# A change to a kernel

A Trainium2 kernel in Tile for eight cores. Each change is traced through the code before it is run; then its result is given, and at the end why.

## The inputs

From the reference program:

~~~python
D_MODEL = 1024
BATCH = 1
SEQ = 512
DEPTH = 1
GRID_W = 64
CTX_LEN = 256
HEAD_DIM = 64
NA_WIDTH = D_MODEL // 2
NA_HEADS = NA_WIDTH // HEAD_DIM
NA_ROWS = 8
NA_COLS = 16
CONV_CH = D_MODEL // 4
CONV_K = 3
FOURIER_WIDTH = D_MODEL - NA_WIDTH - CONV_CH
FOURIER_GROUPS = 4
FOURIER_GROUP_DIM = FOURIER_WIDTH // FOURIER_GROUPS
IN_WIDTH = 3 * NA_WIDTH + 3 * CONV_CH + FOURIER_WIDTH
N_EXPERTS = 16
CAPACITY_FACTOR = 2
EXPERT_HIDDEN = 256 * (-(-8 * D_MODEL // (3 * 256)))
N_MOD = 6
RMS_EPS = 1e-6
NEG_INF = -1e30
kernel_name = 'hybrid_na_conv_fourier_ec_block'
_drawn_inputs = setup_float32
def setup_float32(seed: int = 0) -> dict:
    key = jax.random.key(0)
    ks = jax.random.split(key, 20)
    d = D_MODEL
    nrm = lambda k, shape, s: jax.random.normal(k, shape, jnp.float32) * s
    return {
        'x': nrm(ks[0], (BATCH, SEQ, d), 1.0),
        'c': nrm(ks[1], (BATCH, d), 1.0),
        'ctx': nrm(ks[2], (BATCH, CTX_LEN, d), 1.0),
        'c_ctx': nrm(ks[3], (d,), 1.0),
        'w_mod': nrm(ks[4], (DEPTH, d, N_MOD * d), 0.5 * d ** -0.5),
        'b_mod': nrm(ks[5], (DEPTH, N_MOD * d), 0.02),
        'g_pre_mix': 1.0 + nrm(ks[6], (DEPTH, d), 0.05),
        'g_post_mix': 1.0 + nrm(ks[7], (DEPTH, d), 0.05),
        'g_pre_ffn': 1.0 + nrm(ks[8], (DEPTH, d), 0.05),
        'g_post_ffn': 1.0 + nrm(ks[9], (DEPTH, d), 0.05),
        'w_in': nrm(ks[10], (DEPTH, d, IN_WIDTH), d ** -0.5),
        'rpb': nrm(ks[11], (DEPTH, NA_HEADS, 2 * NA_ROWS - 1, 2 * NA_COLS - 1), 0.1),
        'conv_w': nrm(ks[12], (DEPTH, CONV_K, CONV_CH), CONV_K ** -0.5),
        'g_mix_out': 1.0 + nrm(ks[13], (DEPTH, d), 0.05),
        'w_out': nrm(ks[14], (DEPTH, d, d), d ** -0.5),
        'w_router': nrm(ks[15], (DEPTH, d, N_EXPERTS), d ** -0.5),
        'w_gate': nrm(ks[16], (DEPTH, N_EXPERTS, d, EXPERT_HIDDEN), d ** -0.5),
        'w_up': nrm(ks[17], (DEPTH, N_EXPERTS, d, EXPERT_HIDDEN), d ** -0.5),
        'w_down': nrm(ks[18], (DEPTH, N_EXPERTS, EXPERT_HIDDEN, d), EXPERT_HIDDEN ** -0.5),
    }
def setup_float32(seed=0):
    import zlib
    import numpy as np
    out = dict(_drawn_inputs(seed))
    spreads = {}
    factors = {'g_post_ffn': 3.803, 'rpb': 2.994}
    for name, (base, spread) in spreads.items():
        noise = np.random.default_rng([zlib.crc32(name.encode()), seed]).standard_normal(out[name].shape)
        drawn = base * np.exp(spread * noise) if base else spread * noise
        out[name] = jnp.asarray(drawn.astype(out[name].dtype))
    for name, factor in factors.items():
        out[name] = (out[name] * factor).astype(out[name].dtype)
    return out
def setup_inputs():
    return {k: jnp.asarray(v).astype(jnp.bfloat16) for k, v in setup_float32(0).items()}
~~~

## The kernel

This version passes the check below. Parts that the changes do not touch are left out, as marked.

~~~python
import numpy as np
import concourse.bass as bass
from concourse import mybir
BF = mybir.dt.bfloat16
F32 = mybir.dt.float32
ALU = mybir.AluOpType
ACTF = mybir.ActivationFunctionType
AX = mybir.AxisListType
EPS = 1e-6
TINY = 1e-37
def input_shard_spec():
    a = ("core_a", "core_b", "hbm")
# ... lines 13 to 20 left out
def _constants():
    p = np.arange(128)
# ... lines 23 to 29 stand in the diff
    s = 1.0 / np.sqrt(32768.0)
    dft = np.stack(
        [np.concatenate([np.cos(a2)[:, h * 32:(h + 1) * 32], np.sin(a2)[:, h * 32:(h + 1) * 32]], axis=1) * s for h in range(2)]
    ).astype(np.float32)
    cl = p // 8
    j = np.arange(32)
    ckr = j - 8
    mask = np.zeros((128, 3, 32, 8), np.float32)
    for v, c0 in enumerate((0, 16, 48)):
        cq = c0 + cl
        cs = np.clip(cq - 8, 0, 48)
        ck = c0 + ckr
        ok = (ck[None, :] >= cs[:, None]) & (ck[None, :] < cs[:, None] + 16) & (ck[None, :] >= 0) & (ck[None, :] < 64)
        mask[:, v] = np.where(ok, 0.0, -1e30)[:, :, None]
    r = p % 8
# ... lines 45 to 61 stand in the diff
        return ap.to_broadcast(shape)
# ... lines 63 to 86 stand in the diff
        END = 99
        idf = al("idf", [128, 128], F32, 0, END)
        idb = al("idb", [128, 128], BF, 0, END)
        ones = al("ones", [128, 128], F32, 0, END)
        gmat = al("gmat", [128, 128], F32, 0, 6)
        epsc = al("epsc", [128, 1], F32, 0, END)
        dmy = al("dmy", [128, 1], F32, 0, END)
        io64 = al("io64", [64, 64], F32, 0, END)
        vec = al("vec", [128, 104], F32, 0, 6)
        vecc = al("vecc", [128, 16], F32, 0, 6)
        modall = al("modall", [128, 8, 12], F32, 0, 6)
        YR = al("YR", [128, 8, 64], F32, 0, 6)
        G1 = al("G1", [128, 8], F32, 0, END)
        A2 = al("A2", [128, 8], F32, 0, END)
        SH2 = al("SH2", [128, 8], F32, 0, END)
# ... lines 102 to 158 stand in the diff
        stream = [cfd]
        def wdma(out, in_):
            d = SP.dma_start(out=out, in_=in_)
            if len(stream) >= 3:
                tc.add_manual_dep(
                    d.ins, stream[-3].ins.name,
                    mybir.DependencyInfo(mybir.DependencyClass.Sync, mybir.DependencyReason.DATA),
# ... lines 166 to 184 stand in the diff
            dv = ins["w_down"][0, e].rearrange("(t p) d -> p t d", p=128)
# ... lines 186 to 208 stand in the diff
        V.memset(epsc[:], EPS)
        V.memset(ones[:], 1.0 / 1024)
        V.memset(gmat[:], 0.0)
# ... lines 212 to 217 stand in the diff
        V.tensor_copy(vecc[:], pvt[:])
        ex = al("ex", [128, 16], F32, 0, 0)
        A.activation(ex[:], vecc[:], ACTF.Exp, scale=-1.0)
# ... lines 221 to 226 left out
        V.tensor_copy(s4[:, :, 0:2], sv)
        V.tensor_tensor(s4[:, :, 2:4], sv, s4[:, :, 0:2], ALU.subtract)
# ... lines 229 to 238 stand in the diff
            if cl == 0:
# ... lines 240 to 248 stand in the diff
                T.matmul(pm[:, b, :], wmod[:, k, b * 128:(b + 1) * 128], s4[:, k, :], start=(k == 0), stop=(k == 7))
        pms = al("pms", [128, 6, 4], F32, 0, 0)
        V.tensor_copy(pms[:], pm[:])
        modl = al("modl", [128, 6, 2], F32, 0, 1)
        V.tensor_tensor(modl[:], pms[:, :, 0:2], pms[:, :, 2:4], ALU.add)
        Y = al("Y", [128, 512], F32, 3, 5)
        with tc.collective(replica_groups=groups, shared_outs=[modall[:], YR[:]], sems=2) as cc:
# ... lines 256 to 326 stand in the diff
                n = c1 - c0
                pp = ps((128, 256 if which else 512))
                hi, lo, src = (wch, wcl, cT) if which else (wh, wl, xT)
                o0 = 0 if which else c0
                for k in range(8):
# ... lines 332 to 354 stand in the diff
            project(3)
            V.tensor_tensor(tD[:], pg[3][:], R[:, 512:768], ALU.mult)
            V.tensor_scalar(kcT[:], tD[0:64, :], bias[0:64, 3:4], None, ALU.add)
            A.activation(vcT[:], tD[64:128, :], ACTF.Identity, bias=bias[64:128, 3:4])
            project(1)
            V.tensor_tensor(tB[:], pg[1][:], R[:, 0:512], ALU.mult)
            V.tensor_scalar(vT[:, 64:576], tB[0:64, :], bias[0:64, 1:2], None, ALU.add)
# ... lines 362 to 367 stand in the diff
                T.matmul(p_[:, 0:256], qT[:, b * 128:(b + 1) * 128], kT[:, b * 128:b * 128 + 256], start=True, stop=False)
                T.matmul(p_[:, 0:256], idb[:], BB[:, (0, 1, 1, 2)[b], :], start=False, stop=True)
                T.matmul(p_[:, 256:512], qT[:, b * 128:(b + 1) * 128], kcT[:], start=True, stop=True)
                pS.append(p_)
            project(2)
            pv = ps((128, 7, 64))
            for jx in range(5):
# ... lines 375 to 393 stand in the diff
            pd = ps((128, 4, 64))
            for a in range(4):
                T.matmul(pd[:, a, :], fT[:, a * 128:(a + 1) * 128], dfts[:], start=True, stop=True)
            pna = ps((64, 512), acc=True)
# ... lines 398 to 405 stand in the diff
                for c, vi in enumerate((b, b + 1, 5, 6)):
                    T.matmul(pna[:, b * 128:(b + 1) * 128], vk[:, vi, :], sT[:, c * 128:(c + 1) * 128], start=(c == 0), stop=(c == 3))
            sTs = [attend(0), attend(1)]
            values(0, sTs[0])
            sTs.append(attend(2))
# ... lines 411 to 442 stand in the diff
            V.tensor_tensor(
                Y[64:96, :].rearrange("p (c r) -> p c r", r=8), bgS[:].rearrange("p (c r) -> p c r", r=8),
                zc[:].rearrange("p (r c) -> p c r", r=8), ALU.mult)
            pf = ps((32, 4, 128))
            for t2 in range(4):
                T.matmul(pf[:, t2, :], ab[:, t2, 0:32], cfs[:, t2 * 128:(t2 + 1) * 128], start=True, stop=False)
                T.matmul(pf[:, t2, :], ab[:, t2, 32:64], cfs[:, 512 + t2 * 128:512 + (t2 + 1) * 128], start=False, stop=True)
            A.copy(
                Y[96:128, :].rearrange("p (l t r) -> p t l r", t=4, r=8),
# ... lines 452 to 458 stand in the diff
        AF = al("AF", [64, 8, 2], F32, 5, 7)
        with tc.collective(replica_groups=groups, shared_outs=[AF[:], HG[:]], sems=2) as cc:
            V.tensor_tensor(G1[:], mod[:, 16:24, 0], gpost, ALU.mult)
# ... lines 462 to 468 stand in the diff
            shr = al("shr", [64, 16], F32, 5, 5)
            V.tensor_copy(shr[:], pc[:])
# ... lines 471 to 474 left out
            yhl = al("yhl", [128, 2, 8, 64], BF, 5, 5)
# ... lines 476 to 485 left out
            A.activation(sq[:], YR[:], ACTF.Square)
            V.tensor_tensor(yn[:], YR[:], od(gmx), ALU.mult)
            rstd(gmat)
# ... lines 489 to 499 stand in the diff
            V.tensor_tensor(x1[:], x1[:], ot(rg[:]), ALU.mult)
            V.tensor_tensor(x1[:], x1[:], xm[:], ALU.add)
            A.activation(sq[:], x1[:], ACTF.Square)
# ... lines 503 to 509 left out
            T.matmul(pq1[:], sr[:], ones[:, 0:1], start=True, stop=True)
            pq = ps((128, 64))
            T.matmul(pq[:], ones[:], sr[:], start=True, stop=True)
# ... lines 513 to 519 stand in the diff
            lm = al("lm", [64, 1], F32, 5, 5)
            V.tensor_reduce(lm[:], lg[:], AX.X, ALU.max, negate=True)
            aff = al("aff", [64, 16], F32, 5, 6)
            ls = al("ls", [64, 1], F32, 5, 5)
# ... lines 524 to 527 left out
            inc = cc.remote_dma_broadcast_einops(AF[:], aff[:], remote_sem=cc.sems[0], rearrange="R p (S e) -> S p R e")
            cc.wait_inc(cc.sems[0], inc, acquire=[AF[:]])
            V.tensor_tensor(h2[:], h2[:], ot(rg[:]), ALU.mult)
            h2b = al("h2b", [128, 8, 64], BF, 5, 5)
            V.tensor_tensor(h2b[:], h2[:], od(SH2[:]), ALU.add)
            ph = ps((64, 1024), BF)
            for d in range(8):
# ... lines 535 to 556 stand in the diff
            pa = ps()
# ... lines 558 to 568 left out
            S = al("S", [64, 8, 2, 64], BF, 6, 6)
# ... lines 570 to 574 left out
            for q in range(2):
                px = ps((128, 4, 128))
                for dd in range(4):
                    d = 4 * q + dd
                    for r in range(8):
                        T.matmul(px[:, dd, :], HG[:, r, d * 128:(d + 1) * 128], S[:, r, :, :].rearrange("p e s -> p (e s)"), start=(r == 0), stop=(r == 7))
                (A.copy if q else V.tensor_copy)(xsT[:, 4 * q:4 * q + 4, :], px[:])
            Sg = al("Sg", [64, 8, 2, 64], BF, 6, 7)
# ... lines 583 to 589 stand in the diff
        hidr = [al(f"hq{i}", [128, 2, 64], BF, 7, END) for i in range(2)]
        oT = al("oT", [128, 8, 64], BF, 7, END)
        oS = al("oS", [128, 1024], BF, 7, END)
        sgT = al("sgT", [128, 512], BF, 7, END)
        x1t = al("x1t", [64, 1024], F32, 7, END)
        g2t = al("g2t", [64, 1024], F32, 7, END)
# ... lines 596 to 607 left out
        def token_rows(q):
            p1 = ps((64, 512))
            p2 = ps((64, 512))
            for dd in range(4):
                d = 4 * q + dd
                T.transpose(p1[:, dd * 128:(dd + 1) * 128], x1[:, d, :], idf[:])
# ... lines 614 to 620 stand in the diff
                for f in range(2):
                    for d in range(8):
                        T.matmul(pD0[:, d, :], t[:, f, d * 128:(d + 1) * 128], hid[:, f, :], start=(ci == 0 and f == 0 and d == 0), stop=(ci == NC - 1 and f == 1 and d == 7))
            hid = gate_up(0, 0)
            for ci in range(NC):
# ... lines 626 to 628 left out
                if ci == 2:
# ... lines 630 to 633 left out
                    inc = cc.remote_dma_broadcast_einops(SGm[:], sgT[:], remote_sem=cc.sems[0], rearrange="R p (S t) -> S p R t")
                    cc.wait_inc(cc.sems[0], inc, acquire=[SGm[:]])
# ... lines 636 to 641 left out
            for cb in range(4):
                inc = cc.remote_dma_broadcast_einops(
                    OG[cb][0:64], oS[0:64, cb * 256:cb * 256 + 256], remote_sem=cc.sems[1 + cb], repeat="R p f -> S p R f")
                cc.wait_inc(cc.sems[1 + cb], inc, acquire=[OG[cb][0:64]])
            for ci in range(1, NC):
# ... lines 647 to 678 stand in the diff
~~~

## The check

Each version is built for the chip and then run in the instruction-level simulator with its race detector on. The run must end, and the outputs must be finite and agree with the reference within bounds. A version can fail by a data race, a semaphore race, a deadlock, NaN or inf, wrong values, a read of memory that it has not written, or a refusal by the build. The simulator fills memory that was never written with NaN and refuses most reads of bytes that still belong to an earlier tile. Tile gives a tile its slot at its first write; tiles of one tag take their slots in the order in which the code first writes them, while other ready work may be reordered; a deadlock over slots is found when the kernel is built.

## Change 1, to the kernel above

~~~diff
--- before.py
+++ after.py
@@ -23,7 +23,6 @@
     t2, ul, ur = np.meshgrid(np.arange(4), np.arange(16), np.arange(8), indexing="ij")
     t = (4 * (ur * 16 + ul) + t2).reshape(-1)
     ang = 2 * np.pi * ((p[:, None] * t[None, :]) % 512) / 512
-    onehot = (p[:, None] // 8 == np.arange(16)[None, :]).astype(np.float32)
     cf = np.concatenate([np.cos(ang), -np.sin(ang)], axis=1).astype(np.float32)
     c = np.arange(64)
     a2 = 2 * np.pi * ((c[:, None] * c[None, :]) % 64) / 64
@@ -45,17 +44,16 @@
     ohr = np.zeros((15, 8, 128), np.float32)
     for rk in range(8):
         ohr[rk - r + 7, rk, p] = 1.0
-    return cf, dft, mask.reshape(128, 768), ohr.reshape(15, 1024), onehot
+    return cf, dft, mask.reshape(128, 768), ohr.reshape(15, 1024)
 def kernel(tc, ins, outs):
     import ml_dtypes
     nc = tc.nc
     V, A, T, G, SP = nc.vector, nc.scalar, nc.tensor, nc.gpsimd, nc.sync
-    cf, dft, mask, ohr, onehot = _constants()
+    cf, dft, mask, ohr = _constants()
     cf_d = nc.inline_tensor(cf, name="cf_const")
     dft_d = nc.inline_tensor(dft, name="dft_const")
     mask_d = nc.inline_tensor(mask.astype(ml_dtypes.bfloat16), name="mask_const")
     ohr_d = nc.inline_tensor(ohr.astype(ml_dtypes.bfloat16), name="ohr_const")
-    onh_d = nc.inline_tensor(onehot, name="onh_const")
     pid = nc.partition_id()
     groups = [list(range(8))]
     def bc(ap, shape):
@@ -63,24 +61,24 @@
     from contextlib import ExitStack
     es = ExitStack()
     with es:
-        ARENA = 68 * 1024
-        NS = 33
+        ARENA = 54 * 1024
+        NS = 37
         RING = es.enter_context(tc.sbuf_pool(name="ring", bufs=1))
         AR = es.enter_context(tc.sbuf_pool(name="arena", bufs=1))
         PS = es.enter_context(tc.psum_pool(name="ps", bufs=1))
-        placed = []
-        named = []
-        def al(name, shape, dt, a, b):
+        placed = {False: [], True: []}
+        def al(name, shape, dt, a, b, top=False):
             size = int(np.prod(shape[1:])) * (4 if dt == F32 else 2)
             size = -(-size // 32) * 32
             off = 0
-            for o, s in sorted((o, s) for o, s, pa, pb in placed if not (pb < a or b < pa)):
+            for o, s in sorted((o, s) for o, s, pa, pb in placed[top] if not (pb < a or b < pa)):
                 if o - off >= size:
                     break
                 off = max(off, o + s)
-            assert off + size <= ARENA, (name, off + size, [(n_, o_, s_) for n_, o_, s_, pa, pb in named if not (pb < a or b < pa)])
-            placed.append((off, size, a, b))
-            named.append((name, off, size, a, b))
+            assert off + size <= (NS * 4096 if top else ARENA), (name, off + size)
+            placed[top].append((off, size, a, b))
+            if top:
+                return RING.tile(list(shape), dt, name=name, tag=name, offset=NS * 4096 - off - size)
             return AR.tile(list(shape), dt, name=name, tag=name, offset=off)
         def ps(shape=(128, 512), dt=F32, acc=False):
             return PS.tile(list(shape), dt, name="ps", tag="acc" if acc else "ps", bufs=1 if acc else 7)
@@ -102,57 +100,45 @@
         G2 = al("G2", [128, 8], F32, 0, END)
         x1 = al("x1", [128, 8, 64], F32, 0, END)
         wrf = al("wrf", [128, 8, 16], F32, 0, 6)
-        vst0 = al("vst0", [16, 128], BF, 0, 0)
-        vst1 = al("vst1", [91, 128], BF, 0, 0)
-        wmod = al("wmod", [128, 8, 768], BF, 0, 0)
-        rpbs = al("rpbs", [15, 31], BF, 0, 0)
-        ohrs = al("ohrs", [15, 8, 128], BF, 0, 0)
+        vst0 = al("vst0", [16, 128], BF, 0, 0, top=True)
+        vstA = al("vstA", [56, 128], BF, 0, 0, top=True)
+        vstB = al("vstB", [35, 128], BF, 0, 3)
+        wmod = al("wmod", [128, 8, 768], BF, 0, 0, top=True)
+        rpbs = al("rpbs", [15, 31], BF, 0, 0, top=True)
+        ohrs = al("ohrs", [15, 8, 128], BF, 0, 0, top=True)
         onh = al("onh", [128, 16], F32, 0, 0)
-        msk = al("msk", [128, 3, 256], BF, 0, 0)
-        xr = al("xr", [128, 6, 1024], BF, 0, 1)
-        w = al("w", [128, 8, 352], BF, 0, 2)
+        msk = al("msk", [128, 3, 256], BF, 0, 2, top=True)
+        xr = al("xr", [128, 6, 1024], BF, 0, 2, top=True)
+        w = al("w", [128, 8, 352], BF, 0, 2, top=True)
         cfs = al("cfs", [128, 1024], F32, 0, 4)
         dfts = al("dfts", [64, 64], F32, 0, 4)
         wrb = al("wrb", [128, 8, 16], BF, 0, 4)
-        G.memset(vst1[:], 0.0)
+        V.memset(vstB[:], 0.0)
         rows = lambda src: src.rearrange("(t p) -> t p", p=128)
+        wmv = ins["w_mod"][0].rearrange("(t p) f -> p t f", p=128)
+        A.dma_start(out=wmod[:], in_=wmv)
         SP.dma_start(out=vst0[0:8, :], in_=rows(ins["c"][0]))
         SP.dma_start(out=vst0[8:16, :], in_=rows(ins["c_ctx"]))
         SP.dma_start(out=rpbs[:], in_=ins["rpb"][0, 0])
         SP.dma_start(out=ohrs[:], in_=ohr_d[:, :].rearrange("d (k p) -> d k p", k=8))
-        SP.dma_start(out=onh[:], in_=onh_d[:, :])
+        A.dma_start(out=xr[:, 0:4, :], in_=ins["x"][0].rearrange("(i p) d -> p i d", p=128))
+        A.dma_start(out=xr[:, 4:6, :], in_=ins["ctx"][0].rearrange("(i p) d -> p i d", p=128))
+        SP.dma_start(out=vstA[0:48, :], in_=rows(ins["b_mod"][0]))
+        SP.dma_start(out=vstA[48:56, :], in_=rows(ins["g_pre_mix"][0]))
+        win = ins["w_in"][0].rearrange("(t p) f -> p t f", p=128)
+        for g in range(3):
+            SP.dma_start(out=w[:, :, 64 * g:64 * g + 64], in_=win[:, :, bass.ds(pid * 64 + 512 * g, 64)])
+        SP.dma_start(out=w[:, :, 192:256], in_=win[:, :, bass.ds((pid // 2) * 64 + 2304, 64)])
+        for g in range(3):
+            SP.dma_start(out=w[:, :, 256 + 32 * g:288 + 32 * g], in_=win[:, :, bass.ds(pid * 32 + 1536 + 256 * g, 32)])
+        for i, nm in enumerate(("g_post_mix", "g_pre_ffn", "g_post_ffn")):
+            G.dma_start(out=vstB[8 * i:8 * i + 8, :], in_=rows(ins[nm][0]))
+        gm = ins["g_mix_out"][0]
+        G.dma_start(out=vstB[24:32, 0:64], in_=gm[0:512].rearrange("(r p) -> r p", p=64))
+        G.dma_start(out=vstB[24:32, 64:96], in_=gm[512:768].rearrange("(r p) -> r p", p=32))
+        G.dma_start(out=vstB[24:32, 96:128], in_=gm[768:1024].rearrange("(r p) -> r p", p=32))
+        G.dma_start(out=vstB[32:35, 0:32], in_=ins["conv_w"][0])
         SP.dma_start(out=msk[:], in_=mask_d[:, :].rearrange("p (v f) -> p v f", v=3))
-        wmv = ins["w_mod"][0].rearrange("(t p) f -> p t f", p=128)
-        xv = ins["x"][0].rearrange("(i p) d -> p i d", p=128)
-        cv = ins["ctx"][0].rearrange("(i p) d -> p i d", p=128)
-        A.dma_start(out=wmod[:, 0:4, :], in_=wmv[:, 0:4, :])
-        A.dma_start(out=wmod[:, 4:8, :], in_=wmv[:, 4:8, :])
-        A.dma_start(out=xr[:, 0:2, :], in_=xv[:, 0:2, :])
-        A.dma_start(out=xr[:, 2:4, :], in_=xv[:, 2:4, :])
-        A.dma_start(out=xr[:, 4:6, :], in_=cv)
-        for i, nm in enumerate(("g_pre_mix", "g_post_mix", "g_pre_ffn", "g_post_ffn")):
-            SP.dma_start(out=vst1[8 * i:8 * i + 8, :], in_=rows(ins[nm][0]))
-        gm = ins["g_mix_out"][0]
-        SP.dma_start(out=vst1[32:40, 0:64], in_=gm[0:512].rearrange("(r p) -> r p", p=64))
-        SP.dma_start(out=vst1[32:40, 64:96], in_=gm[512:768].rearrange("(r p) -> r p", p=32))
-        SP.dma_start(out=vst1[32:40, 96:128], in_=gm[768:1024].rearrange("(r p) -> r p", p=32))
-        SP.dma_start(out=vst1[40:88, :], in_=rows(ins["b_mod"][0]))
-        SP.dma_start(out=vst1[88:91, 0:32], in_=ins["conv_w"][0])
-        win = ins["w_in"][0]
-        for g in range(3):
-            SP.dma_start(
-                out=w[:, :, 64 * g:64 * g + 64],
-                in_=win[:, bass.ds(pid * 64 + 512 * g, 64)].rearrange("(t p) f -> p t f", p=128),
-            )
-        SP.dma_start(
-            out=w[:, :, 192:256],
-            in_=win[:, bass.ds((pid // 2) * 64 + 2304, 64)].rearrange("(t p) f -> p t f", p=128),
-        )
-        for g in range(3):
-            SP.dma_start(
-                out=w[:, :, 256 + 32 * g:288 + 32 * g],
-                in_=win[:, bass.ds(pid * 32 + 1536 + 256 * g, 32)].rearrange("(t p) f -> p t f", p=128),
-            )
         SP.dma_start(out=dfts[:], in_=dft_d[bass.ds(pid % 2, 1), :, :].rearrange("a p f -> (a p) f"))
         SP.dma_start(out=wrb[:], in_=ins["w_router"][0].rearrange("(t p) e -> p t e", p=128))
         cfd = SP.dma_start(out=cfs[:], in_=cf_d[:, :])
@@ -166,19 +152,28 @@
                     reason="bounded depth of the weight stream",
                 )
             stream.append(d)
-        def slot(shape):
-            return RING.tile(shape, BF, name="wt", tag="wt", bufs=NS)
+        nslot = [0]
+        def slot(shape, n=1):
+            i = nslot[0]
+            nslot[0] += n
+            return RING.tile(shape, BF, name=f"wt{i}", tag=f"wt{i}", offset=(i % NS) * 4096)
         wov = ins["w_out"][0]
-        wo = []
-        for h in range(4):
-            t = slot([128, 2, 1024])
-            wo.append(t)
-            sl_ = slice(2 * h, 2 * h + 2)
-            SP.dma_start(out=t[0:64], in_=wov[0:512].rearrange("(r p) d -> p r d", p=64)[:, sl_])
-            SP.dma_start(out=t[64:96], in_=wov[512:768].rearrange("(r p) d -> p r d", p=32)[:, sl_])
-            wdma(t[96:128], wov[768:1024].rearrange("(r p) d -> p r d", p=32)[:, sl_])
+        wo = slot([128, 8, 1024], 4)
+        SP.dma_start(out=wo[0:64], in_=wov[0:512].rearrange("(r p) d -> p r d", p=64))
+        wdma(wo[64:96], wov[512:768].rearrange("(r p) d -> p r d", p=32))
+        wdma(wo[96:128], wov[768:1024].rearrange("(r p) d -> p r d", p=32))
         NC = 11
         gt, ut, dt_, db = {}, {}, {}, {}
+        jobs = []
+        def load(store, key, shape, part, view):
+            def job():
+                t = slot(shape)
+                wdma(t[:] if part is None else t[:, :part, :], view)
+                store[key] = t
+            jobs.append(job)
+        def pump(upto):
+            while jobs and nslot[0] < upto:
+                jobs.pop(0)()
         def stream_expert(e):
             gv = ins["w_gate"][0, e].rearrange("(t p) f -> p t f", p=128)
             uv = ins["w_up"][0, e].rearrange("(t p) f -> p t f", p=128)
@@ -186,23 +181,17 @@
             for ci in range(NC):
                 j = 256 * ci
                 for store, view in ((gt, gv), (ut, uv)):
-                    t = slot([128, 8, 256])
-                    wdma(t[:], view[:, :, j:j + 256])
-                    store[e, ci] = t
+                    load(store, (e, ci), [128, 8, 256], None, view[:, :, j:j + 256])
                 if e == 0:
-                    t = slot([128, 2, 1024])
-                    wdma(t[:], dv[:, 2 * ci:2 * ci + 2, :])
-                    dt_[ci] = t
+                    load(dt_, ci, [128, 2, 1024], None, dv[:, 2 * ci:2 * ci + 2, :])
             if e == 1:
                 for cb in range(4):
                     for f0 in range(0, 22, 8):
                         f1 = min(22, f0 + 8)
-                        t = slot([128, 8, 256])
-                        wdma(t[:, :f1 - f0, :], dv[:, f0:f1, cb * 256:cb * 256 + 256])
-                        for f in range(f0, f1):
-                            db[cb, f] = (t, f - f0)
+                        load(db, (cb, f0 // 8), [128, 8, 256], f1 - f0, dv[:, f0:f1, cb * 256:cb * 256 + 256])
         stream_expert(0)
         stream_expert(1)
+        pump(NS - 15)
         G.memset(idf[:], 0.0)
         G.affine_select(out=idf[:], in_=idf[:], compare_op=ALU.not_equal, fill=1.0, base=0, pattern=[[-1, 128]], channel_multiplier=1)
         V.tensor_copy(idb[:], idf[:])
@@ -212,6 +201,9 @@
         V.memset(gmat[0:64, 0:64], 1.0 / 512)
         V.memset(gmat[64:96, 64:96], 1.0 / 256)
         V.memset(gmat[96:128, 96:128], 1.0 / 256)
+        G.memset(onh[:], 1.0)
+        G.affine_select(out=onh[:], in_=onh[:], compare_op=ALU.is_ge, fill=0.0, base=0, pattern=[[-8, 16]], channel_multiplier=1)
+        G.affine_select(out=onh[:], in_=onh[:], compare_op=ALU.is_ge, fill=0.0, base=7, pattern=[[8, 16]], channel_multiplier=-1)
         G.iota(io64[:], pattern=[[1, 64]], base=0, channel_multiplier=0, allow_small_or_imprecise_dtypes=True)
         pvt = ps((128, 16), BF)
         T.transpose(pvt[:], vst0[:], idb[0:16, 0:16])
@@ -229,10 +221,10 @@
         pe_ = ps((128, 8, 31))
         for rk in range(8):
             T.matmul(pe_[:, rk, :], ohrs[:, rk, :], rpbs[:], start=True, stop=True)
-        eT = al("eT", [128, 8, 48], F32, 0, 0)
+        eT = al("eT", [128, 8, 48], F32, 0, 0, top=True)
         V.memset(eT[:], 0.0)
         V.tensor_copy(eT[:, :, 8:39], pe_[:])
-        bacc_ = al("bacc", [128, 32, 8], F32, 0, 0)
+        bacc_ = al("bacc", [128, 32, 8], F32, 0, 2, top=True)
         for cl in range(16):
             s = 15 - cl
             src = eT[:, :, s:s + 32].rearrange("p r j -> p j r")
@@ -240,9 +232,6 @@
                 V.tensor_scalar(bacc_[:], src, onh[:, 0:1], None, ALU.mult)
             else:
                 V.scalar_tensor_tensor(bacc_[:], src, onh[:, cl:cl + 1], bacc_[:], ALU.mult, ALU.add)
-        BB = al("BB", [128, 3, 256], BF, 0, 4)
-        V.tensor_tensor(
-            BB[:], bc(bacc_[:].rearrange("p j r -> p (j r)").unsqueeze(1), [128, 3, 256]), msk[:], ALU.add)
         pm = ps((128, 6, 4))
         for b in range(6):
             for k in range(8):
@@ -256,71 +245,64 @@
             inc = cc.remote_dma_broadcast_einops(
                 modall[:], modl[:].rearrange("p b c -> p (b c)"), remote_sem=cc.sems[0], repeat="R p f -> S p R f")
             cc.wait_inc(cc.sems[0], inc, acquire=[modall[:]])
-            pvt = ps((128, 91), BF)
-            T.transpose(pvt[:], vst1[:], idb[0:91, 0:91])
-            A.copy(vec[:, 0:91], pvt[:])
-            gpre, gpost, gpf, gpo = (vec[:, 8 * i:8 * i + 8] for i in range(4))
-            gmx = vec[:, 32:40]
-            bmod = vec[:, 40:88]
-            cw = vec[0:32, 88:91]
-            xT = al("xT", [128, 8, 512], BF, 1, 3)
-            cT = al("cT", [128, 8, 256], BF, 1, 3)
-            ss = al("ss", [128, 6], F32, 1, 1)
-            junk = al("junk", [128, 1024], BF, 1, 1)
+            natrow = al("natrow", [128, 512], F32, 0, 5)
+            natc = al("natc", [128, 8], F32, 0, 5)
+            G.iota(natrow[:].rearrange("p (c r) -> p c r", r=8), pattern=[[1, 64], [64, 8]], base=0, channel_multiplier=0, allow_small_or_imprecise_dtypes=True)
+            G.iota(natc[:], pattern=[[8, 8]], base=0, channel_multiplier=0, allow_small_or_imprecise_dtypes=True)
+            pvt = ps((128, 56), BF)
+            T.transpose(pvt[:], vstA[:], idb[0:56, 0:56])
+            V.tensor_copy(vec[:, 0:56], pvt[:])
+            bmod, gpre = vec[:, 0:48], vec[:, 48:56]
+            xT = al("xT", [128, 8, 512], BF, 1, 3.4, top=True)
+            cT = al("cT", [128, 8, 256], BF, 1, 3.1, top=True)
+            junk = al("junk", [128, 1024], BF, 1, 2, top=True)
+            junk2 = al("junk2", [128, 1024], BF, 1, 2, top=True)
             for k in range(8):
                 pt = ps((128, 512), BF)
                 for i in range(4):
                     T.transpose(pt[:, i * 128:(i + 1) * 128], xr[:, i, k * 128:(k + 1) * 128], idb[:])
-                V.tensor_copy(xT[:, k, :].rearrange("p (c r) -> p r c", r=8), pt[:].rearrange("p (r c) -> p r c", r=8))
+                (A.copy if k % 2 else V.tensor_copy)(xT[:, k, :].rearrange("p (c r) -> p r c", r=8), pt[:].rearrange("p (r c) -> p r c", r=8))
+            mod = al("mod", [128, 48, 2], F32, 1, 4)
+            V.tensor_tensor(
+                mod[:], modall[:].rearrange("p r (b c) -> p (r b) c", c=2),
+                bc(bmod.unsqueeze(2), [128, 48, 2]), ALU.add)
+            a1 = al("a1", [128, 2, 8], F32, 1, 2, top=True)
+            for c in range(2):
+                V.scalar_tensor_tensor(a1[:, c, :], mod[:, 8:16, c], 1.0, gpre, ALU.add, ALU.mult)
+            wh = al("wh", [128, 8, 352], BF, 1, 3.4, top=True)
+            wl = al("wl", [128, 8, 352], BF, 1, 3.4, top=True)
+            wch = al("wch", [128, 8, 128], BF, 1, 3.1, top=True)
+            wcl = al("wcl", [128, 8, 128], BF, 1, 3.1, top=True)
+            for k in range(8):
+                A.activation(wh[:, k, :], w[:, k, :], ACTF.Copy, scale=a1[:, 0, k:k + 1])
+                V.scalar_tensor_tensor(wl[:, k, :], w[:, k, :], a1[:, 0, k:k + 1], wh[:, k, :], ALU.mult, ALU.subtract)
+            for k in range(8):
+                G.tensor_scalar(wch[:, k, :], w[:, k, 64:192], a1[:, 1, k:k + 1], None, ALU.mult)
             for k in range(0, 8, 2):
                 pt = ps((128, 2, 256), BF)
                 for kk in range(2):
                     for i in range(2):
                         T.transpose(pt[:, kk, i * 128:(i + 1) * 128], xr[:, 4 + i, (k + kk) * 128:(k + kk + 1) * 128], idb[:])
                 V.tensor_copy(cT[:, k:k + 2, :], pt[:])
-            for i in range(6):
+            ss = al("ss", [128, 6], F32, 1, 2, top=True)
+            rs = al("rs", [128, 6], F32, 1, 2, top=True)
+            R = al("R", [128, 768], F32, 1, 3.4, top=True)
+            for i in range(4):
                 A.activation(junk[:], xr[:, i, :], ACTF.Square, accum_out=ss[:, i:i + 1])
-            xm = al("xm", [128, 8, 64], BF, 1, 5)
-            G.tensor_copy(xm[:], xT[:, :, bass.ds(pid * 64, 64)])
-            rs = al("rs", [128, 6], F32, 1, 2)
+            for k in range(8):
+                V.scalar_tensor_tensor(wcl[:, k, :], w[:, k, 64:192], a1[:, 1, k:k + 1], wch[:, k, :], ALU.mult, ALU.subtract)
+            for i in range(4, 6):
+                V.scalar_tensor_tensor(junk2[:], xr[:, i, :], 1.0, xr[:, i, :], ALU.mult, ALU.mult, accum_out=ss[:, i:i + 1])
             A.activation(rs[:], ss[:], ACTF.Sqrt, bias=epsc[:], scale=1.0 / 1024)
-            A.activation(dmy[:], epsc[:], ACTF.Exp)
+            A.activation(dmy[:], rs[:, 0:1], ACTF.Exp, scale=0.0)
             V.reciprocal(rs[:], rs[:])
-            R = al("R", [128, 768], F32, 1, 3)
-            pr = ps()
-            for i in range(4):
-                T.matmul(pr[:, i * 128:(i + 1) * 128], bc(rs[:, i:i + 1], [128, 128]), idf[:], start=True, stop=True)
-            A.copy(R[:, 0:512].rearrange("p (c r) -> p r c", r=8), pr[:].rearrange("p (r c) -> p r c", r=8))
-            pr2 = ps((128, 256))
-            for i in range(2):
-                T.matmul(pr2[:, i * 128:(i + 1) * 128], bc(rs[:, 4 + i:5 + i], [128, 128]), idf[:], start=True, stop=True)
-            A.copy(R[:, 512:768], pr2[:])
-            mod = al("mod", [128, 48, 2], F32, 1, 3)
-            V.tensor_tensor(
-                mod[:], modall[:].rearrange("p r (b c) -> p (r b) c", c=2),
-                bc(bmod.unsqueeze(2), [128, 48, 2]), ALU.add)
-            a1 = al("a1", [128, 2, 8], F32, 1, 2)
-            for c in range(2):
-                V.scalar_tensor_tensor(a1[:, c, :], mod[:, 8:16, c], 1.0, gpre, ALU.add, ALU.mult)
-            shl = al("shl", [128, 8, 2, 2], BF, 1, 2)
+            shl = al("shl", [128, 8, 2, 2], BF, 1, 2, top=True)
             V.tensor_copy(shl[:, :, :, 0], mod[:, 0:8, :])
             V.tensor_tensor(shl[:, :, :, 1], mod[:, 0:8, :], shl[:, :, :, 0], ALU.subtract)
-            wh = al("wh", [128, 8, 352], BF, 1, 3)
-            wl = al("wl", [128, 8, 352], BF, 1, 3)
-            wch = al("wch", [128, 8, 128], BF, 1, 3)
-            wcl = al("wcl", [128, 8, 128], BF, 1, 3)
-            for k in range(8):
-                A.activation(wh[:, k, :], w[:, k, :], ACTF.Copy, scale=a1[:, 0, k:k + 1])
-                V.scalar_tensor_tensor(wl[:, k, :], w[:, k, :], a1[:, 0, k:k + 1], wh[:, k, :], ALU.mult, ALU.subtract)
-            for k in range(8):
-                A.activation(wch[:, k, :], w[:, k, 64:192], ACTF.Copy, scale=a1[:, 1, k:k + 1])
-                V.scalar_tensor_tensor(wcl[:, k, :], w[:, k, 64:192], a1[:, 1, k:k + 1], wch[:, k, :], ALU.mult, ALU.subtract)
-            pb = ps((128, 4, 2))
-            bias = al("bias", [128, 4], F32, 2, 4)
+            BB = al("BB", [128, 3, 256], BF, 2, 4)
+            V.tensor_tensor(
+                BB[:], bc(bacc_[:].rearrange("p j r -> p (j r)").unsqueeze(1), [128, 3, 256]), msk[:], ALU.add)
             cols = ((0, 128, 0), (128, 256, 0), (256, 352, 0), (64, 192, 1))
-            for gi, (c0, c1, which) in enumerate(cols):
-                for k in range(8):
-                    T.matmul(pb[0:c1 - c0, gi, :], w[:, k, c0:c1], shl[:, k, which, :], start=(k == 0), stop=(k == 7))
             pg = {}
             def project(gi):
                 c0, c1, which = cols[gi]
@@ -332,23 +314,36 @@
                     T.matmul(pp[0:n, :], hi[:, k, o0:o0 + n], src[:, k, :], start=(k == 0), stop=False)
                     T.matmul(pp[0:n, :], lo[:, k, o0:o0 + n], src[:, k, :], start=False, stop=(k == 7))
                 pg[gi] = pp
-            tA = al("tA", [128, 512], F32, 3, 3)
-            tB = al("tB", [128, 512], F32, 3, 3)
-            tC = al("tC", [96, 512], F32, 3, 4)
-            tD = al("tD", [128, 256], F32, 3, 3)
-            qT = al("qT", [64, 512], F32, 3, 4)
-            kT = al("kT", [64, 640], F32, 3, 4)
+            tA = al("tA", [128, 512], F32, 3, 3.1, top=True)
+            tD = al("tD", [128, 256], F32, 3.1, 3.2, top=True)
+            tB = al("tB", [128, 512], F32, 3.2, 3.3, top=True)
+            tC = al("tC", [96, 512], F32, 3.4, 4, top=True)
+            qT = al("qT", [64, 512], F32, 3, 4, top=True)
+            kT = al("kT", [64, 640], F32, 3, 4, top=True)
             kcT = al("kcT", [64, 256], F32, 3, 4)
-            vT = al("vT", [64, 640], F32, 3, 4)
+            vT = al("vT", [64, 640], F32, 3, 4, top=True)
             vcT = al("vcT", [64, 256], F32, 3, 4)
-            fT = al("fT", [64, 512], F32, 3, 4)
+            fT = al("fT", [64, 512], F32, 3, 4, top=True)
             project(0)
             for t in (kT, vT):
                 G.memset(t[:, 0:64], 0.0)
                 G.memset(t[:, 576:640], 0.0)
+            pb = ps((128, 4, 2))
+            bias = al("bias", [128, 4], F32, 2, 4)
+            for gi, (c0, c1, which) in enumerate(cols):
+                for k in range(8):
+                    T.matmul(pb[0:c1 - c0, gi, :], w[:, k, c0:c1], shl[:, k, which, :], start=(k == 0), stop=(k == 7))
             for gi, (c0, c1, which) in enumerate(cols):
                 n = c1 - c0
                 V.tensor_reduce(bias[0:n, gi:gi + 1], pb[0:n, gi, :], AX.X, ALU.add)
+            pr = ps()
+            for i in range(4):
+                T.matmul(pr[:, i * 128:(i + 1) * 128], bc(rs[:, i:i + 1], [128, 128]), idf[:], start=True, stop=True)
+            A.copy(R[:, 0:512].rearrange("p (c r) -> p r c", r=8), pr[:].rearrange("p (r c) -> p r c", r=8))
+            pr2 = ps((128, 256))
+            for i in range(2):
+                T.matmul(pr2[:, i * 128:(i + 1) * 128], bc(rs[:, 4 + i:5 + i], [128, 128]), idf[:], start=True, stop=True)
+            A.copy(R[:, 512:768], pr2[:])
             V.tensor_tensor(tA[:], pg[0][:], R[:, 0:512], ALU.mult)
             V.tensor_scalar(qT[:], tA[0:64, :], bias[0:64, 0:1], 0.125, ALU.add, ALU.mult)
             A.activation(kT[:, 64:576], tA[64:128, :], ACTF.Identity, bias=bias[64:128, 0:1])
@@ -362,6 +357,14 @@
             A.activation(
                 fT[:].rearrange("p (r c) -> p c r", r=8), tB[64:128, :].rearrange("p (c r) -> p c r", r=8),
                 ACTF.Identity, bias=bias[64:128, 1:2])
+            xm = al("xm", [128, 8, 64], BF, 3, 5)
+            G.tensor_copy(xm[:], xT[:, :, bass.ds(pid * 64, 64)])
+            pvt = ps((128, 35), BF)
+            T.transpose(pvt[:], vstB[:], idb[0:35, 0:35])
+            V.tensor_copy(vec[:, 56:91], pvt[:])
+            gpost, gpf, gpo = (vec[:, 56 + 8 * i:64 + 8 * i] for i in range(3))
+            gmx = vec[:, 80:88]
+            cw = vec[0:32, 88:91]
             pS = []
             for b in range(4):
                 p_ = ps()
@@ -375,19 +378,17 @@
                 T.transpose(pv[:, jx, :], vT[:, jx * 128:(jx + 1) * 128], idf[0:64, 0:64])
             for jx in range(2):
                 T.transpose(pv[:, 5 + jx, :], vcT[:, jx * 128:(jx + 1) * 128], idf[0:64, 0:64])
-            vk = al("vk", [128, 7, 64], F32, 3.5, 4)
-            sS, dg = [], []
+            vk = al("vk", [128, 7, 64], F32, 3.4, 4)
+            sS = []
             for b in range(4):
                 mx = al(f"mx{b}", [128, 1], F32, 3, 4)
                 V.tensor_reduce(mx[:], pS[b][:], AX.X, ALU.max, negate=True)
                 sm = al(f"sm{b}", [128, 1], F32, 3, 4)
-                t = al(f"sS{b}", [128, 512], F32, 3.5, 4)
+                t = al(f"sS{b}", [128, 512], F32, 3.3, 4, top=True)
                 A.activation(t[:], pS[b][:], ACTF.Exp, bias=mx[:], accum_out=sm[:])
                 V.reciprocal(sm[:], sm[:])
-                d_ = al(f"dg{b}", [128, 128], F32, 3.5, 4)
-                V.tensor_scalar(d_[:], idf[:], sm[:], None, ALU.mult)
+                V.tensor_scalar(t[:], t[:], sm[:], None, ALU.mult)
                 sS.append(t)
-                dg.append(d_)
                 if b == 0:
                     V.tensor_copy(vk[:], pv[:])
                     V.tensor_tensor(tC[:], pg[2][0:96, :], R[0:96, 0:512], ALU.mult)
@@ -398,8 +399,8 @@
             def attend(b):
                 pT = ps()
                 for c in range(4):
-                    T.matmul(pT[:, c * 128:(c + 1) * 128], sS[b][:, c * 128:(c + 1) * 128], dg[b][:], start=True, stop=True)
-                sT = al(f"sT{b}", [128, 512], F32, 4, 4)
+                    T.transpose(pT[:, c * 128:(c + 1) * 128], sS[b][:, c * 128:(c + 1) * 128], idf[:])
+                sT = al(f"sT{b}", [128, 512], F32, 4, 4, top=True)
                 (A.copy if b % 2 else V.tensor_copy)(sT[:], pT[:])
                 return sT
             def values(b, sT):
@@ -411,32 +412,32 @@
             values(1, sTs[1])
             sTs.append(attend(3))
             values(2, sTs[2])
-            bgS = al("bgS", [32, 512], F32, 3.6, 4)
-            cgS = al("cgS", [32, 512], F32, 3.6, 4)
-            uS = al("uS", [32, 512], F32, 3.6, 4)
+            bgS = al("bgS", [32, 512], F32, 3.6, 4, top=True)
+            cgS = al("cgS", [32, 512], F32, 3.6, 4, top=True)
+            uS = al("uS", [32, 512], F32, 3.6, 4, top=True)
             G.tensor_scalar(bgS[:], tC[0:32, :], bias[0:32, 2:3], None, ALU.add)
             A.activation(cgS[:], tC[32:64, :], ACTF.Identity, bias=bias[32:64, 2:3])
             A.activation(uS[:], tC[64:96, :], ACTF.Identity, bias=bias[64:96, 2:3])
-            zp = al("zp", [32, 514], F32, 3.6, 4)
+            zp = al("zp", [32, 514], F32, 3.6, 4, top=True)
             G.memset(zp[:, 0:1], 0.0)
             G.memset(zp[:, 513:514], 0.0)
             G.tensor_tensor(
                 zp[:, 1:513].rearrange("p (r c) -> p c r", r=8), cgS[:].rearrange("p (c r) -> p c r", r=8),
                 uS[:].rearrange("p (c r) -> p c r", r=8), ALU.mult)
-            ds_ = al("ds", [128, 4, 64], F32, 4, 4)
+            ds_ = al("ds", [128, 4, 64], F32, 4, 4, top=True)
             V.tensor_copy(ds_[:], pd[:])
-            ef = al("ef", [128, 2, 64], F32, 4, 4)
-            gh = al("gh", [128, 2, 64], F32, 4, 4)
+            ef = al("ef", [128, 2, 64], F32, 4, 4, top=True)
+            gh = al("gh", [128, 2, 64], F32, 4, 4, top=True)
             V.tensor_tensor(ef[:], ds_[:, 0:2, :], ds_[:, 2:4, :], ALU.add)
             V.tensor_tensor(gh[:], ds_[:, 0:2, :], ds_[:, 2:4, :], ALU.subtract)
-            ab = al("ab", [128, 4, 64], F32, 4, 4)
+            ab = al("ab", [128, 4, 64], F32, 4, 4, top=True)
             V.tensor_tensor(ab[:, 0, :], ef[:, 0, :], ef[:, 1, :], ALU.add)
             V.tensor_tensor(ab[:, 2, :], ef[:, 0, :], ef[:, 1, :], ALU.subtract)
             V.tensor_tensor(ab[:, 1, 0:32], gh[:, 0, 0:32], gh[:, 1, 32:64], ALU.subtract)
             V.tensor_tensor(ab[:, 1, 32:64], gh[:, 0, 32:64], gh[:, 1, 0:32], ALU.add)
             V.tensor_tensor(ab[:, 3, 0:32], gh[:, 0, 0:32], gh[:, 1, 32:64], ALU.add)
             V.tensor_tensor(ab[:, 3, 32:64], gh[:, 0, 32:64], gh[:, 1, 0:32], ALU.subtract)
-            zc = al("zc", [32, 512], F32, 3.6, 4)
+            zc = al("zc", [32, 512], F32, 3.6, 4, top=True)
             V.tensor_scalar(zc[:], zp[:, 0:512], cw[:, 0:1], None, ALU.mult)
             V.scalar_tensor_tensor(zc[:], zp[:, 1:513], cw[:, 1:2], zc[:], ALU.mult, ALU.add)
             V.scalar_tensor_tensor(zc[:], zp[:, 2:514], cw[:, 2:3], zc[:], ALU.mult, ALU.add)
@@ -452,7 +453,8 @@
                 pf[:].rearrange("p t (l r) -> p t l r", r=8))
             values(3, sTs[3])
             V.tensor_copy(Y[0:64, :], pna[:])
-            A.activation(dmy[:], epsc[:], ACTF.Sqrt)
+            A.activation(dmy[:], sTs[3][:, 0:1], ACTF.Sqrt, scale=0.0, bias=epsc[:])
+            pump(10 ** 6)
             inc = cc.remote_dma_broadcast_einops(YR[:], Y[:], remote_sem=cc.sems[1], rearrange="R p (S t) -> S p R t")
             cc.wait_inc(cc.sems[1], inc, acquire=[YR[:]])
         HG = al("HG", [64, 8, 1024], BF, 5, 6)
@@ -462,7 +464,7 @@
             V.scalar_tensor_tensor(A2[:], mod[:, 32:40, 0], 1.0, gpf, ALU.add, ALU.mult)
             V.tensor_copy(SH2[:], mod[:, 24:32, 0])
             V.tensor_tensor(G2[:], mod[:, 40:48, 0], gpo, ALU.mult)
-            V.tensor_copy(wrf[:], wrb[:])
+            G.tensor_copy(wrf[:], wrb[:])
             pc = ps((64, 16))
             for d in range(8):
                 T.matmul(pc[:], bc(SH2[:, d:d + 1], [128, 64]), wrf[:, d, :], start=(d == 0), stop=(d == 7))
@@ -489,11 +491,20 @@
             V.tensor_tensor(yn[:], yn[:], ot(rg[:]), ALU.mult)
             A.copy(yhl[:, 0], yn[:])
             V.tensor_tensor(yhl[:, 1], yn[:], yhl[:, 0], ALU.subtract)
+            mt = al("mt", [128, 8, 512], BF, 5, 6)
+            natd = al("natd", [128, 1], F32, 4, 5)
+            pt64 = ps((64, 1))
+            T.matmul(pt64[:], natrow[0:1, 0:64], ones[0:1, 0:1], start=True, stop=True)
+            for hh in range(2):
+                A.activation(natd[hh * 64:hh * 64 + 64, 0:1], pt64[:], ACTF.Copy, scale=1024.0)
+            V.tensor_scalar(natc[:], natc[:], natd[:, 0:1], None, ALU.add)
+            for r in range(8):
+                V.tensor_scalar(mt[:, r, :], natrow[:], natc[:, r:r + 1], -TINY, ALU.is_lt, ALU.mult)
             po = ps((128, 8, 64))
             for d in range(8):
                 for h in range(2):
                     for r in range(8):
-                        T.matmul(po[:, d, :], wo[r // 2][:, r % 2, d * 128:(d + 1) * 128], yhl[:, h, r, :], start=(r == 0 and h == 0), stop=(r == 7 and h == 1))
+                        T.matmul(po[:, d, :], wo[:, r, d * 128:(d + 1) * 128], yhl[:, h, r, :], start=(r == 0 and h == 0), stop=(r == 7 and h == 1))
             A.activation(sq[:], po[:], ACTF.Square)
             V.tensor_tensor(x1[:], po[:], od(G1[:]), ALU.mult)
             rstd(ones)
@@ -513,7 +524,7 @@
             rc1 = al("rc1", [64, 1], F32, 5, 5)
             A.activation(rc1[:], pq1[:], ACTF.Sqrt, bias=epsc[0:64])
             A.activation(rg[:], pq[:], ACTF.Sqrt, bias=epsc[:])
-            A.activation(dmy[:], epsc[:], ACTF.Exp)
+            A.activation(dmy[0:64], rc1[:], ACTF.Exp, scale=0.0)
             V.reciprocal(rc1[:], rc1[:])
             lg = al("lg", [64, 16], F32, 5, 5)
             V.scalar_tensor_tensor(lg[:], pl[:], rc1[:], shr[:], ALU.mult, ALU.add)
@@ -535,22 +546,9 @@
                 T.transpose(ph[:, d * 128:(d + 1) * 128], h2b[:, d, :], idb[:])
             hm = al("hm", [64, 1024], BF, 5, 6)
             A.copy(hm[:], ph[:])
-            A.activation(dmy[:], epsc[:], ACTF.Silu)
+            A.activation(dmy[0:64], ls[:], ACTF.Silu, scale=0.0)
             inc = cc.remote_dma_broadcast_einops(HG[:], hm[:], remote_sem=cc.sems[1], repeat="R p f -> S p R f")
             cc.wait_inc(cc.sems[1], inc, acquire=[HG[:]])
-            natrow = al("natrow", [128, 512], F32, 5, 5)
-            G.iota(natrow[:].rearrange("p (c r) -> p c r", r=8), pattern=[[1, 64], [64, 8]], base=0, channel_multiplier=0, allow_small_or_imprecise_dtypes=True)
-            mt = al("mt", [128, 8, 512], BF, 5, 6)
-            natc = al("natc", [128, 8], F32, 5, 5)
-            natd = al("natd", [128, 1], F32, 5, 5)
-            G.iota(natc[:], pattern=[[8, 8]], base=0, channel_multiplier=0, allow_small_or_imprecise_dtypes=True)
-            pt64 = ps((64, 1))
-            T.matmul(pt64[:], natrow[0:1, 0:64], ones[0:1, 0:1], start=True, stop=True)
-            for hh in range(2):
-                A.activation(natd[hh * 64:hh * 64 + 64, 0:1], pt64[:], ACTF.Copy, scale=1024.0)
-            G.tensor_scalar(natc[:], natc[:], natd[:, 0:1], None, ALU.add)
-            for r in range(8):
-                G.tensor_scalar(mt[:, r, :], natrow[:], natc[:, r:r + 1], -TINY, ALU.is_lt, ALU.mult)
             acol = al("acol", [128, 8], F32, 6, 6)
             for e in range(2):
                 A.copy(acol[e * 64:(e + 1) * 64, :], AF[:, :, e])
@@ -583,7 +581,6 @@
             for e in range(2):
                 G.tensor_tensor(Sg[:, :, e, :], S[:, :, e, :], bc(AF[:, :, e].unsqueeze(2), [64, 8, 64]), ALU.mult)
         OG = [al(f"OG{cb}", [128, 8, 256], BF, 7, END) for cb in range(4)]
-        O = al("O", [64, 8, 1024], BF, 7, END)
         SGm = al("SGm", [128, 8, 64], BF, 7, END)
         hid1 = al("hid1", [128, 22, 64], BF, 7, END)
         slr = [al(f"sl{i}", [128, 2, 64], F32, 7, END) for i in range(2)]
@@ -614,7 +611,7 @@
                 T.matmul(p2[:, dd * 128:(dd + 1) * 128], bc(G2[:, d:d + 1], [128, 64]), idf[:], start=True, stop=True)
             A.copy(x1t[:, q * 512:(q + 1) * 512], p1[:])
             A.copy(g2t[:, q * 512:(q + 1) * 512], p2[:])
-        with tc.collective(replica_groups=groups, shared_outs=[t[:] for t in OG] + [SGm[:], O[:]], sems=10) as cc:
+        with tc.collective(replica_groups=groups, shared_outs=[t[:] for t in OG] + [SGm[:]], sems=9) as cc:
             pD0 = ps((128, 8, 64), acc=True)
             def down0(ci, hid):
                 t = dt_[ci]
@@ -647,32 +644,41 @@
                 gate_up(1, ci)
                 if ci in (2, 4):
                     token_rows(ci // 2 - 1)
-            A.activation(dmy[:], epsc[:], ACTF.Sqrt)
+            A.activation(dmy[:], hid1[:, 21, 0:1], ACTF.Sqrt, scale=0.0, bias=epsc[:])
             fs = al("fs", [64, 4], F32, 7, END)
             jf = al("jf", [64, 256], F32, 7, END)
             for cb in range(4):
                 pD = ps((128, 256))
                 for f in range(22):
-                    t, fi = db[cb, f]
+                    t, fi = db[cb, f // 8], f % 8
                     T.matmul(pD[64:128, :], hid1[:, f, :], t[:, fi, :], start=(f == 0), stop=(f == 21))
                 V.tensor_copy(oS[64:128, cb * 256:cb * 256 + 256], pD[64:128, :])
                 inc = cc.remote_dma_broadcast_einops(
                     OG[cb][64:128], oS[64:128, cb * 256:cb * 256 + 256], remote_sem=cc.sems[5 + cb], repeat="R p f -> S p R f")
                 cc.wait_inc(cc.sems[5 + cb], inc, acquire=[OG[cb][64:128]])
+            fr = al("fr", [64, 1], F32, 7, END)
+            ob = al("ob", [64, 1024], BF, 7, END)
             for cb in range(4):
                 pF = ps((64, 256))
                 for r in range(8):
                     T.matmul(pF[:], SGm[:, r, :], OG[cb][:, r, :], start=(r == 0), stop=(r == 7))
                 A.activation(jf[:], pF[:], ACTF.Square, accum_out=fs[:, cb:cb + 1])
                 V.tensor_tensor(g2t[:, cb * 256:cb * 256 + 256], pF[:], g2t[:, cb * 256:cb * 256 + 256], ALU.mult)
-            fr = al("fr", [64, 1], F32, 7, END)
+        O = slot([64, 8, 1024], 4)
+        with tc.collective(replica_groups=groups, shared_outs=[O[:]], sems=2) as cc:
             V.tensor_reduce(fr[:], fs[:], AX.X, ALU.add)
             A.activation(fr[:], fr[:], ACTF.Sqrt, bias=epsc[0:64], scale=1.0 / 1024)
             V.reciprocal(fr[:], fr[:])
-            ob = al("ob", [64, 1024], BF, 7, END)
-            V.scalar_tensor_tensor(ob[:], g2t[:], fr[:], x1t[:], ALU.mult, ALU.add)
-            inc = cc.remote_dma_broadcast_einops(O[:], ob[:], remote_sem=cc.sems[9], repeat="R p f -> S p R f")
-            cc.wait_inc(cc.sems[9], inc, acquire=[O[:]])
+            for q in range(2):
+                sl_ = slice(q * 512, q * 512 + 512)
+                V.scalar_tensor_tensor(ob[:, sl_], g2t[:, sl_], fr[:], x1t[:, sl_], ALU.mult, ALU.add)
+                inc = cc.remote_dma_broadcast_einops(O[:, :, sl_], ob[:, sl_], remote_sem=cc.sems[q], repeat="R p f -> S p R f")
+                cc.wait_inc(cc.sems[q], inc, acquire=[O[:, :, sl_]])
+        global PK
+        PK = [(t, max(o + z for o, z, _, _ in placed[t])) for t in placed]
+        print("PEAK", PK)
         ov = outs[0][0].rearrange("(r R l) d -> l r R d", r=8, R=8)
-        for l in range(8):
-            (SP, A)[l % 2].dma_start(out=ov[l], in_=O[l * 8:(l + 1) * 8, :, :])
+        for q in range(2):
+            sl_ = slice(q * 512, q * 512 + 512)
+            for l in range(8):
+                (SP, A)[l % 2].dma_start(out=ov[l][:, :, sl_], in_=O[l * 8:(l + 1) * 8, :, sl_])
~~~

### Trace

1. Hunks in order.
   - Constants: `onehot` is no longer a DRAM constant.
   - `ARENA` 68 to 54 KiB, `NS` 33 to 37; `al(..., top=True)` puts tiles in `RING`, counted down from `NS * 4096`.
   - Input loads: `vst1` becomes `vstA` (56 rows) and `vstB` (35 rows), on new queues and in a new order.
   - Weights: `slot` gives each tile its own tag and offset; `wo` is one tile of four slots; `jobs`/`pump` defer loads.
   - `onh` comes from two `affine_select`s.
   - Phase 1: reordering, `junk2` squares on Vector, `wch` on GpSimd, `BB` later.
   - Phase 3: `pb`, `pr`, `pr2` after `project(0)`; `xm` and the `vstB` transpose later.
   - Attention: `dg` removed, `sS` scaled in place.
   - `natrow`, `natc`, `mt` moved earlier.
   - Tail: `O` moves to a ring slot and a second collective, sent in halves; `sems` 10 to 9.

2. `vec` columns. `vstA` rows 0..47 are `b_mod` and 48..55 `g_pre_mix`, so `bmod` is `vec[:, 0:48]` and `gpre` is 48:56. `vstB` rows are 0-7 post_mix, 8-15 pre_ffn, 16-23 post_ffn, 24-31 mix_out, 32-34 conv. After `V.tensor_copy(vec[:, 56:91], pvt[:])` they are 56, 64, 72, 80:88 and 88:91, which match `gpost, gpf, gpo`, `gmx`, `cw`. The conv rows fill only columns 0:32; are the others NaN? `V.memset(vstB[:], 0.0)` covers them, and `vstA` is written whole.

3. `onh`. The first select keeps 1 where p - 8m >= 0, the second where 7 - p + 8m >= 0, so p // 8 == m. At p=127 only m=15 survives. That equals the removed constant.

4. Top region in bytes, offsets counted down from 151552. Phase 0: `vst0` 0-256, `vstA` -512, `wmod` -12800, `rpbs` -12864, `ohrs` -14912, `msk` -16448, `xr` -28736, `w` -34368, `eT` -35904, `bacc` -36928. Phase 1: `xT` 0-8192, `cT` -12288, `junk` -14336; `junk2` does not fit below 14912 and goes to 36928-38976; `wh` -44608, `wl` -50240, `wch` -52288, `wcl` -54336, `R` -57408. The small `a1`, `ss`, `rs`, `shl` sit at 14336-14528. The peak is 57408.
   `pump(NS - 15)` stops at 22 slots, leaving 15 * 4096 = 61440 bytes. The preloaded weights do not touch the top tiles, with 4032 bytes spare.

5. Phase 3 reuse. Does a new tile sit on one with a later reader in the code?
   - `tA` 12288-14336 lies on `junk`, already finished.
   - `tD` 14336-15360 lies on `shl` and `rs`, whose last readers (`pb`, `pr`, `pr2`) are issued before `project(3)`.
   - `qT` 15360, `kT` 17408, `vT` 19968 and `fT` 22528 lie on `msk`/`xr`. The `kT` memset follows all `xr` readers, and `BB`, the `msk` reader, precedes `project(0)`.
   - `w`, read by `pb`, is overlaid only by `bgS` and its followers at 28672.
   - `tB` and `tC` share 8192-10240; `tC` is written after the last `tB` read.
   - `sS0` takes 10240, `sS1` 12288, `sS2` 24576, `sS3` 26624; `cT` and `tA` are finished.
   - `sT0..3` take 0-8192 over `xT`, after `xm` and `project(2)`.
   Each overlay follows its predecessor's last use in the code.

6. Ring trips. Jobs number 33 for expert 0 and 22 + 12 for expert 1, so indices run 4..70. Index 4 is gate 0; 21 is the last early one; 22 comes from `pump(10 ** 6)`, after the phase 4 code; 37 wraps onto bytes 0-4096 of `wo`. That load is issued in the code before the `po` matmuls that read `wo`. Is this a cycle? `wt37` waits for the release of `wo`, which needs only `po`, and `po` needs no weight past index 3. Index 41 waits for gate 0 of expert 0, present from the start. Index 70 uses slot 33, the down tile of `ci` 9, consumed before it is needed. The chain on `stream[-3]` runs the same way as consumption.

7. Could a load of index 22 or later take top bytes before a late tile such as `R` or `sS0` is first written? It has no data input, and the tags differ. The code places these loads after the phase 4 code; if overlapping offsets are given in code order, nothing is stranded. The printed lines do not settle that builder behaviour, so a deadlock keeps some weight.

8. `O = slot([64, 8, 1024], 4)` gets i = 71, and 71 % 37 = 34. Offset 139264 plus 16384 is 155648, which is 4096 past `NS * 4096` = 151552. Does it run into the arena? `RING` is opened with no size, so its extent can follow its tiles. The totals are 155648 + at most 55296 = 210944, against about 208 KiB in the Trainium skill's SBUF page. It fits by about 1,900 bytes if the extent is taken from the tiles. The bytes below 151552 belonged to indices 34..36, expert 0's last chunk, long consumed. The last collective declares `shared_outs=[O[:]]`.

9. Arena, phase 7: persistent tiles 3776, `OG` 16384, `x1t` + `g2t` 8192, and the remaining printed tiles bring about 45 KB, below 55296. `HG` with `mt` in phase 5 reaches roughly 49 KB; some allocations there are left out, so no exact sum is formed.

10. Operands. `wch` on GpSimd, the `natc` and `mt` operations and `junk2` use SBUF only, which for `wch` respects the Trainium skill's PSUM page on GpSimd. The bf16 `mt` holds -1e-37, above the smallest normal. `junk2` computes (x * 1.0) * x with `accum_out` into float32 `ss[:, 4:6]`; this needs a summing accumulator, and the Trainium skill does not say which operation applies. The dummy activations read written, finite columns: `rs`, `rc1`, `ls`, `sTs[3]`, `hid1[:, 21]`.

11. Attention. Formerly exp times diag(1/sum) in a matmul; now `V.tensor_scalar(t[:], t[:], sm[:], None, ALU.mult)` then a float32 transpose against `idf`. The value is the same, and `accum_out=sm` comes from the activation before the scaling.

12. PSUM. Tag `ps` has 7 slots. At the fullest point `pS` holds four, with `pg[2]`, `pv`, `pd`: seven. `pT` comes after the exps free the `pS` tiles. The new `pt64` place is between short-lived tiles. No cycle over slots.

13. `natrow` and `natc` are alive (0,5), written by iota before use; `natd` is written on both halves before `V.tensor_scalar(natc...)`. `db[cb, f // 8], f % 8` matches keys `f0 // 8`; at f=21 it reads row 5 of a tile loaded to 6.

14. Semaphores: the collective with `sems=9` uses 0, 1..4, 5..8, nine in all. The last uses `cc.sems[q]` for each half, one increment source each, acquiring exactly `O[:, :, sl_]`. The output DMAs read half q of partitions l*8..l*8+7, matching `ov[l]`.

15. Forecast: no certain fault stands. The riskiest new access is the set of deferred weight loads landing on the top tiles, closed in code order by `pump(10 ** 6)` after phase 4 and by the 57408 against 61440 bytes of `pump(NS - 15)`. What doubt remains is a slot deadlock or a space refusal over `O` passing the ring end; then the `junk2` accumulator. A pass is expected.

Verdict before the run: it passes the check (chance of passing: 71 in 100).

### Result

The version passed the check.

## Why change 1 passed

A near version deadlocked:

~~~text
concourse.bass_interp.DeadlockException: Deadlock detected!
Tile ps_468 (needed by I-469, InstMatmult from kernel.py::259) is waiting for a slot of tag 'ps' (without tag= or offset=, a tile's tag is its name) of pool 'ps' (bufs=7); all of that tag's slots are held by ps_333, ps_432, ps_438, ps_444, ps_450, ps_456, ps_462.
Tile wt28_220 (needed by I-221, InstDMACopy from kernel.py::147) is waiting for a slot of tag 'wt28' (without tag= or offset=, a tile's tag is its name) of pool 'ring' (bufs=1); live tiles on the bytes of that tag's free slots: w_136.
[cut]
~~~

From that version to this one (the hunks that bear on the fault; one other is left out):

~~~diff
--- before.py
+++ after.py
@@ -165,4 +165,14 @@
         NC = 11
         gt, ut, dt_, db = {}, {}, {}, {}
+        jobs = []
+        def load(store, key, shape, part, view):
+            def job():
+                t = slot(shape)
+                wdma(t[:] if part is None else t[:, :part, :], view)
+                store[key] = t
+            jobs.append(job)
+        def pump(upto):
+            while jobs and nslot[0] < upto:
+                jobs.pop(0)()
         def stream_expert(e):
             gv = ins["w_gate"][0, e].rearrange("(t p) f -> p t f", p=128)
@@ -172,21 +182,15 @@
                 j = 256 * ci
                 for store, view in ((gt, gv), (ut, uv)):
-                    t = slot([128, 8, 256])
-                    wdma(t[:], view[:, :, j:j + 256])
-                    store[e, ci] = t
+                    load(store, (e, ci), [128, 8, 256], None, view[:, :, j:j + 256])
                 if e == 0:
-                    t = slot([128, 2, 1024])
-                    wdma(t[:], dv[:, 2 * ci:2 * ci + 2, :])
-                    dt_[ci] = t
+                    load(dt_, ci, [128, 2, 1024], None, dv[:, 2 * ci:2 * ci + 2, :])
             if e == 1:
                 for cb in range(4):
                     for f0 in range(0, 22, 8):
                         f1 = min(22, f0 + 8)
-                        t = slot([128, 8, 256])
-                        wdma(t[:, :f1 - f0, :], dv[:, f0:f1, cb * 256:cb * 256 + 256])
-                        for f in range(f0, f1):
-                            db[cb, f] = (t, f - f0)
+                        load(db, (cb, f0 // 8), [128, 8, 256], f1 - f0, dv[:, f0:f1, cb * 256:cb * 256 + 256])
         stream_expert(0)
         stream_expert(1)
+        pump(NS - 15)
         G.memset(idf[:], 0.0)
         G.affine_select(out=idf[:], in_=idf[:], compare_op=ALU.not_equal, fill=1.0, base=0, pattern=[[-1, 128]], channel_multiplier=1)
@@ -451,4 +455,5 @@
             V.tensor_copy(Y[0:64, :], pna[:])
             A.activation(dmy[:], sTs[3][:, 0:1], ACTF.Sqrt, scale=0.0, bias=epsc[:])
+            pump(10 ** 6)
             inc = cc.remote_dma_broadcast_einops(YR[:], Y[:], remote_sem=cc.sems[1], rearrange="R p (S t) -> S p R t")
             cc.wait_inc(cc.sems[1], inc, acquire=[YR[:]])
~~~

The riskiest place is the shared ring memory: streamed weights and the `top=True` tiles use the same bytes, so a weight load written too early in the code can wait on a tile whose readers cannot run.

The near version issued every load before the phase 0 and 1 work. `wt28` covers bytes 114688 to 118784. `w` sits at 117184 to 122816, and `eT` at 115648 to 117184. The message names `w_136` as the live tile blocking `wt28`. The readers of `w` come later and need `a1`, which lies on the bytes of `wt33`, or, for `pb`, `shl` on the same bytes and a `ps` slot. `xT` lies on the bytes of `wt35` and `wt36`, which stand earlier in that code. So the transposes could fill `ps` but likely not be copied out: six of the seven held tiles fit the `pt` of `k` 0 to 5, and `ps_333` likely is `pe_`, waiting for `eT`. The printed part of the message does not show the `a1`, `xT` and `eT` waits.

`pump(NS - 15)` ends at index 21, leaving 61440 bytes against a top peak of 57408. `pump(10 ** 6)` places index 22 onward after every top tile has been written in the code, so those loads wait only on releases that do not need them. That a tile takes its slot at its first write comes from the check's text, and that a live tile on a slot's bytes holds it up comes from the message; the order of overlapping offsets across tags is in neither.

On a chip. No chip run of this version is shown, and a pass in the simulator leaves that open.

The trace in hindsight. Steps 4 and 7 decided it: 22 early slots, 4032 bytes spare, and later loads placed after the phase 4 code. The recount confirms 57408, 61440, 67 jobs at indices 4 to 70, and 155648 for the end of `O`.

Step 14, "one increment source each", is false: each broadcast has eight senders adding 2 to every receiver's semaphore, 16 in all or 32 for a Shared destination.

Step 7 left the order of overlapping offsets open, step 8 guessed that the ring's extent follows its tiles, and step 10 left the `accum_out` operation open. The pass shows that all three work for this build and simulator. Step 10's claim that `ls` and `hid1[:, 21]` are written rests on left-out lines, as does part of step 9's space sum.

To carry over. When streamed tiles share bytes at fixed offsets with working tiles, compare where each load stands in the code with the first write and last reader of every tile it covers; a load issued ahead of those can close a slot cycle.
